# A change to a kernel

A Trainium2 kernel in Tile for eight cores. Each change is traced through the code before it is run; then its result is given, and at the end why.

## The inputs

From the reference program:

~~~python
D_MODEL = 4096
BATCH = 1
SEQ = 256
DEPTH = 1
MIX_W = D_MODEL
HEAD_DIM = 128
ATTN_W = MIX_W // 2
CONV_W = MIX_W - ATTN_W
N_ATTN_HEADS = ATTN_W // HEAD_DIM
N_CONV_GROUPS = CONV_W // HEAD_DIM
BLOCK = 256
TOPK = 3
QCHUNK = 32
CONV_WIDTH = 3
NUM_BUCKETS = 32
MAX_DISTANCE = 128
EPS = 1e-6
PROJ_W = 4 * ATTN_W + 4 * CONV_W
kernel_name = "hymba_moba_shortconv_t5bias"
_drawn_inputs = setup_float32
def setup_float32(seed: int = 0) -> dict:
    key = jax.random.key(0)
    ks = jax.random.split(key, 8)
    x = jax.random.normal(ks[0], (BATCH, SEQ, D_MODEL), jnp.float32)
    norm_gain = 1.0 + 0.02 * jax.random.normal(ks[1], (DEPTH, D_MODEL), jnp.float32)
    w_in = jax.random.normal(ks[2], (DEPTH, D_MODEL, PROJ_W), jnp.float32) * D_MODEL ** -0.5
    conv_w = jax.random.normal(ks[3], (DEPTH, CONV_WIDTH, CONV_W), jnp.float32) * CONV_WIDTH ** -0.5
    w_out = jax.random.normal(ks[4], (DEPTH, ATTN_W + CONV_W, D_MODEL), jnp.float32) * (ATTN_W + CONV_W) ** -0.5
    rel_bias = 0.5 * jax.random.normal(ks[5], (NUM_BUCKETS, N_ATTN_HEADS), jnp.float32)
    final_gain = 1.0 + 0.02 * jax.random.normal(ks[6], (D_MODEL,), jnp.float32)
    return {"x": x, "norm_gain": norm_gain, "w_in": w_in, "conv_w": conv_w,
            "w_out": w_out, "rel_bias": rel_bias, "final_gain": final_gain}
def setup_float32(seed=0):
    import zlib
    import numpy as np
    out = dict(_drawn_inputs(seed))
    spreads = {}
    factors = {'norm_gain': 3.477, 'final_gain': 7.926, 'rel_bias': 5.913}
    for name, (base, spread) in spreads.items():
        noise = np.random.default_rng([zlib.crc32(name.encode()), seed]).standard_normal(out[name].shape)
        drawn = base * np.exp(spread * noise) if base else spread * noise
        out[name] = jnp.asarray(drawn.astype(out[name].dtype))
    for name, factor in factors.items():
        out[name] = (out[name] * factor).astype(out[name].dtype)
    return out
def setup_inputs():
    return {k: jnp.asarray(v).astype(jnp.bfloat16) for k, v in setup_float32(0).items()}
~~~

## The kernel

This version passes the check below.

~~~python
import math
import numpy as np
import concourse.bass as bass
from concourse import mybir
from concourse.masks import make_identity
AX = ("core_a", "core_b", "hbm")
F32 = mybir.dt.float32
U16 = mybir.dt.uint16
BF = mybir.dt.bfloat16
ALU = mybir.AluOpType
ACT = mybir.ActivationFunctionType
EPS = 1e-6
D = 4096
NEG = -1e30
def input_shard_spec():
    return {
        "w_out": (None, None, AX),
        "conv_w": (None, None, AX),
        "rel_bias": (None, AX),
        "final_gain": (AX,),
    }
def _bucket(n):
    n = np.maximum(n, 0)
    nf = np.maximum(n, 1).astype(np.float32)
    large = 16 + (np.log(nf / np.float32(16)) / np.float32(math.log(8.0)) * np.float32(16)).astype(np.int32)
    return np.where(n < 16, n, np.minimum(large, 31))
def _onehot():
    t = np.zeros((33, 384), np.float32)
    for i in range(384):
        d = 255 - i
        if d >= 0:
            t[int(_bucket(np.array([d]))[0]), i] = 1.0
        else:
            t[32, i] = 1.0
    return t
def kernel(tc, ins, outs):
    nc = tc.nc
    import ml_dtypes
    x = ins["x"][0, :, :]
    w_in = ins["w_in"][0, :, :].rearrange("(j p e) (s c) -> p j e s c", p=128, e=2, s=8)
    w_out = ins["w_out"][0, :, :].rearrange("(kt p) c -> p kt c", p=128)
    out = outs[0]
    onehot_d = nc.inline_tensor(_onehot().astype(ml_dtypes.bfloat16), name="onehot_tab")
    with (
        tc.sbuf_pool(name="const", bufs=1) as cst,
        tc.sbuf_pool(name="xp", bufs=1) as xp,
        tc.sbuf_pool(name="wp", bufs=16) as wp,
        tc.sbuf_pool(name="wk", bufs=1) as wk,
        tc.psum_pool(name="ps", bufs=1) as ps,
        tc.tile_pool(name="dr", bufs=1, space=bass.MemoryType.DRAM) as dr,
    ):
        def bank(tag, shape=None, dtype=F32):
            return ps.tile(shape or [128, 512], dtype, name=f"ps_{tag}", tag=tag)
        ev_a = wk.tile([128, 8, 512], BF, name="ev_a")
        ev_c = [wk.tile([128, 8, 256], BF, name=f"ev_c{i}") for i in range(2)]
        CUT = ((0, 384), (384, 512))
        ev_t = [[wk.tile([128, 8, (384, 132)[i]], U16, name=f"ev_t{t}{i}") for i in range(2)] for t in range(2)]
        lands = [ev_a, ev_c[0], ev_c[1]] + ev_t[0] + ev_t[1]
        ET = mybir.EngineType
        with (
            tc.collective(replica_groups=[list(range(8))], shared_outs=[e[:] for e in lands], sems=7) as cc,
            tc.manual_schedule(engines={ET.PE, ET.Activation, ET.DVE, ET.SP}),
        ):
            sem_a, sem_c0, sem_c1 = cc.sems[:3]
            sem_t = cc.sems[3:]
            def gather(dst, src, sem):
                inc = cc.remote_dma_broadcast_einops(dst[:], src[:], remote_sem=sem, repeat="R p f -> S p R f")
                cc.wait_inc(sem, inc, acquire=[dst[:]])
            x_sb = [xp.tile([128, 2, 256], BF, name=f"x{j}") for j in range(16)]
            def load_x(eng, j):
                eng.dma_start(out=x_sb[j][:], in_=x[:, j * 256:(j + 1) * 256].rearrange("(t p) c -> p t c", p=128))
            load_x(nc.scalar, 0)
            ng_r = cst.tile([16, 256], BF, name="ng_r")
            nc.scalar.dma_start(out=ng_r[:], in_=ins["norm_gain"][0, :].rearrange("(a b) -> a b", b=256))
            load_x(nc.scalar, 1)
            pid = nc.sync.partition_id()
            w1 = []
            for j in range(16):
                wt = wp.tile([128, 2, 4, 256], BF, name="w", tag="w")
                for a in range(2):
                    if j == 0 and a == 0:
                        for hf in (slice(0, 2), slice(2, 4)):
                            nc.sync.dma_start(out=wt[:, a, hf], in_=w_in[:, j, a, hf, bass.ds(pid * 256, 256)])
                        continue
                    nc.sync.dma_start(out=wt[:, a], in_=w_in[:, j, a, 0:4, bass.ds(pid * 256, 256)])
                    if a == 0 and 0 < j < 15:
                        load_x(nc.sync, j + 1)
                w1.append(wt)
            zeros = cst.tile([128, 512], BF, name="zeros")
            nc.vector.memset(zeros[:], 0.0)
            ones_f = cst.tile([128, 128], F32, name="ones_f")
            nc.vector.memset(ones_f[:], 1.0)
            epst = cst.tile([128, 1], F32, name="epst")
            nc.vector.memset(epst[:], EPS)
            ident = cst.tile([128, 128], BF, name="ident")
            make_identity(nc, ident[:])
            identf = cst.tile([128, 128], F32, name="identf")
            make_identity(nc, identf[:])
            warm = cst.tile([128, 1], F32, name="warm")
            nc.scalar.activation(warm[:], epst[:], ACT.Sqrt)
            tab = cst.tile([33, 2], BF, name="tab")
            nc.vector.memset(tab[32:33, :], NEG)
            nc.scalar.dma_start(out=tab[0:32, :], in_=ins["rel_bias"][:, :])
            oh = cst.tile([33, 384], BF, name="oh")
            nc.scalar.dma_start(out=oh[:], in_=onehot_d[:, :])
            cw_r = cst.tile([6, 128], BF, name="cw_r")
            nc.scalar.dma_start(out=cw_r[:], in_=ins["conv_w"][0, :, :].rearrange("j (i c) -> (j i) c", c=128))
            fg = cst.tile([128, 512], BF, name="fg")
            nc.scalar.dma_start(out=fg[:], in_=ins["final_gain"][:].rearrange("(o c) -> o c", o=1).broadcast_to([128, 512]))
            wm = bank("b0")
            def spin(n, cols):
                for _ in range(n):
                    nc.tensor.matmul(wm[:, 0:cols], zeros[:, 0:128], zeros[:, 0:cols], start=True, stop=True)
            spin(5, 512)
            pg = bank("b1", [128, 16], F32)
            nc.tensor.transpose(pg[:], ng_r[:].bitcast(F32), identf[0:16, 0:16])
            gT = cst.tile([128, 32], F32, name="gT")
            nc.vector.tensor_copy(gT[:], pg[:].bitcast(BF))
            q_ps = bank("a0")
            k_ps = bank("a1")
            v_ps = bank("a2")
            z_ps = bank("a3")
            ssq = cst.tile([128, 16, 2], F32, name="ssq")
            xT = []
            def transp(j):
                tp = bank("b2" if j % 2 == 0 else "b3", [128, 2, 128], F32)
                for t in range(2):
                    nc.tensor.transpose(tp[:, t, :], x_sb[j][:, t, :].bitcast(F32), identf[:])
                xt = xp.tile([128, 2, 256], BF, name=f"xT{j}")
                tv = tp[:].bitcast(BF).rearrange("p t (c e) -> p e (t c)", e=2)
                if j == 0:
                    for a in range(2):
                        nc.vector.tensor_scalar(out=xt[:, a, :], in0=tv[:, a, :], scalar1=gT[:, a:a + 1], scalar2=None, op0=ALU.mult)
                else:
                    nc.vector.tensor_tensor(out=xt[:], in0=tv, in1=gT[:, 2 * j:2 * j + 2].unsqueeze(2).to_broadcast([128, 2, 256]), op=ALU.mult)
                xT.append(xt)
                for t in range(2):
                    sq = wk.tile([128, 256], BF, name="sqj", tag="sqj", bufs=2)
                    nc.scalar.activation(sq[:], x_sb[j][:, t, :], ACT.Square, accum_out=ssq[:, j, t:t + 1])
            def mm1(j):
                xt, wt = xT[j], w1[j]
                for a in range(2):
                    kt = 2 * j + a
                    st, sp = kt == 0, kt == 31
                    for s, p in ((0, q_ps), (1, k_ps), (3, z_ps)):
                        for i in range(2):
                            nc.tensor.matmul(p[:, i * 256:(i + 1) * 256], wt[:, a, s, i * 128:(i + 1) * 128], xt[:, a, :], start=st and i == 0, stop=sp and i == 1, skip_group_check=True)
                    for t in range(2):
                        nc.tensor.matmul(v_ps[:, t * 256:(t + 1) * 256], xt[:, a, t * 128:(t + 1) * 128], wt[:, a, 2, :], start=st and t == 0, stop=sp and t == 1, skip_group_check=True)
            def conv_taps():
                pc = bank("b1", [128, 6], BF)
                nc.tensor.transpose(pc[:], cw_r[:], ident[0:6, 0:6])
                nc.vector.tensor_copy(cw[:], pc[:])
                nc.vector.tensor_copy(tabb[:], tab[:].unsqueeze(2).to_broadcast([33, 2, 128]))
            def bias_row(h):
                rp = bank("b0" if h == 0 else "b1", [128, 384])
                nc.tensor.matmul(rp[:], tabb[:, h, :], oh[:], start=True, stop=True)
                nc.vector.tensor_copy(rs[:, h, :], rp[:])
                nc.scalar.dma_start(out=skew[h, :].rearrange("(p c) -> p c", c=384), in_=rs[:, h, :])
            def load_bias():
                for h in range(2):
                    nc.scalar.dma_start(out=bias[:, h, :], in_=skew[h, 127:127 + 128 * 383].rearrange("(p c) -> p c", c=383)[:, 0:256])
            cw = cst.tile([128, 6], F32, name="cw")
            tabb = cst.tile([33, 2, 128], BF, name="tabb")
            rs = cst.tile([128, 2, 384], BF, name="rs")
            skew = dr.tile([2, 128 * 384], BF, name="skew")
            bias = cst.tile([128, 2, 256], BF, name="bias")
            rstd = cst.tile([128, 2], F32, name="rstd")
            rb = cst.tile([128, 256], F32, name="rb")
            rbh = cst.tile([128, 256], F32, name="rbh")
            rbq = cst.tile([128, 256], F32, name="rbq")
            transp(0)
            spin(7, 128)
            for j in range(16):
                if j < 15:
                    transp(j + 1)
                if j == 4:
                    conv_taps()
                if j in (5, 6):
                    bias_row(j - 5)
                if j == 8:
                    load_bias()
                if j == 15:
                    tot = cst.tile([128, 2], F32, name="tot")
                    nc.vector.tensor_reduce(out=tot[:], in_=ssq[:].rearrange("p j t -> p t j"), axis=mybir.AxisListType.X, op=ALU.add)
                    nc.scalar.activation(rstd[:], tot[:], ACT.Sqrt, scale=1.0 / D, bias=epst[:])
                    nc.scalar.activation(warm[:], rstd[:, 0:1], ACT.Exp)
                    nc.vector.reciprocal(rstd[:], rstd[:])
                mm1(j)
            w2 = {}
            for s in (7, 6, 4, 5):
                for c in range(4):
                    wt = wp.tile([128, 8, 256], BF, name="w", tag="w")
                    j0 = 8 * (c // 2)
                    nc.sync.dma_start(out=wt[:], in_=w_in[:, j0:j0 + 8, c % 2, s, bass.ds(pid * 256, 256)])
                    w2[s, c] = wt
            wo = []
            for c in range(8):
                wt = xp.tile([128, 4, 512], BF, name=f"wo{c}")
                nc.sync.dma_start(out=wt[:], in_=w_out[:, 4 * c:4 * c + 4, :])
                wo.append(wt)
            xres = xp.tile([128, 2, 512], BF, name="xres")
            nc.sync.dma_start(out=xres[:], in_=x.rearrange("(t p) c -> p t c", p=128)[:, :, bass.ds(pid * 512, 512)])
            rbp = bank("b0", [128, 256])
            for t in range(2):
                dg = cst.tile([128, 128], F32, name=f"dg{t}")
                nc.vector.tensor_scalar(out=dg[:], in0=identf[:], scalar1=rstd[:, t:t + 1], scalar2=None, op0=ALU.mult)
                nc.tensor.matmul(rbp[:, t * 128:(t + 1) * 128], ones_f[:], dg[:], start=True, stop=True, skip_group_check=True)
            nc.vector.tensor_copy(rb[:], rbp[:])
            nc.scalar.mul(rbq[:], rbp[:], 128 ** -0.5)
            nc.scalar.mul(rbh[:], rbp[:], 0.5)
            def bc(tile):
                return tile[:].unsqueeze(1).to_broadcast([128, 2, 256])
            def v3(p):
                return p[:].rearrange("p (i c) -> p i c", i=2)
            def proj(p, s, i, alone=False):
                for kt in range(32):
                    c, jj = kt // 8, kt % 8
                    nc.tensor.matmul(
                        p[:, i * 256:(i + 1) * 256], w2[s, c][:, jj, i * 128:(i + 1) * 128], xT[8 * (c // 2) + jj][:, c % 2, :],
                        start=kt == 0 and (alone or i == 0), stop=kt == 31 and (alone or i == 1), skip_group_check=True)
            qT = wk.tile([128, 2, 256], BF, name="qT")
            kT = wk.tile([128, 2, 256], BF, name="kT")
            vS = wk.tile([128, 2, 256], BF, name="vS")
            zh = wk.tile([128, 2, 256], F32, name="zh")
            th = wk.tile([128, 2, 256], F32, name="th", tag="th")
            sz = wk.tile([128, 2, 256], F32, name="sz")
            nc.vector.tensor_tensor(out=qT[:], in0=v3(q_ps), in1=bc(rbq), op=ALU.mult)
            nc.vector.tensor_tensor(out=kT[:], in0=v3(k_ps), in1=bc(rb), op=ALU.mult)
            for t in range(2):
                nc.scalar.mul(vS[:, t, :], v_ps[:, t * 256:(t + 1) * 256], rstd[:, t:t + 1])
            nc.vector.tensor_tensor(out=zh[:], in0=v3(z_ps), in1=bc(rbh), op=ALU.mult)
            zc_ps = bank("b1")
            proj(zc_ps, 7, 0)
            mix_a = wk.tile([128, 512], BF, name="mix_a")
            p_sb = [wk.tile([128, 384], BF, name=f"p{h}") for h in range(2)]
            pT = [wk.tile([128, 384], BF, name=f"pT{h}") for h in range(2)]
            for h in range(2):
                s_ps = bank("a0" if h == 0 else "a1", [128, 384])
                nc.tensor.matmul(s_ps[:, 0:128], qT[:, h, 0:128], kT[:, h, 0:128], start=True, stop=False, skip_group_check=True)
                nc.tensor.matmul(s_ps[:, 128:384], qT[:, h, 128:256], kT[:, h, :], start=False, stop=False, skip_group_check=True)
                nc.tensor.matmul(s_ps[:, 0:128], ident[:], bias[:, h, 128:256], start=False, stop=False, skip_group_check=True)
                nc.tensor.matmul(s_ps[:, 128:384], ident[:], bias[:, h, :], start=False, stop=True, skip_group_check=True)
                for t in range(2):
                    sl = slice(0, 128) if t == 0 else slice(128, 384)
                    nm = wk.tile([128, 1], F32, name=f"nm{h}{t}")
                    sm = wk.tile([128, 1], F32, name=f"sm{h}{t}")
                    nc.vector.reduce_max(nm[:], s_ps[:, sl], axis=mybir.AxisListType.X, negate=True)
                    nc.scalar.activation(p_sb[h][:, sl], s_ps[:, sl], ACT.Exp, bias=nm[:], accum_out=sm[:])
                    nc.vector.reciprocal(sm[:], sm[:])
                    nc.vector.tensor_scalar(out=p_sb[h][:, sl], in0=p_sb[h][:, sl], scalar1=sm[:], scalar2=None, op0=ALU.mult)
            proj(zc_ps, 7, 1)
            zch = wk.tile([128, 2, 256], F32, name="zch")
            zct = wk.tile([128, 2, 256], F32, name="zct")
            g1 = wk.tile([128, 2, 256], F32, name="g1")
            nc.scalar.activation(th[:], zh[:], ACT.Tanh)
            nc.vector.scalar_tensor_tensor(out=sz[:], in0=th[:], scalar=1.0, in1=zh[:], op0=ALU.add, op1=ALU.mult)
            c_ps = bank("b2")
            proj(c_ps, 6, 0)
            pt_ps = bank("a2", [128, 2, 384], BF)
            for h in range(2):
                for i in range(3):
                    nc.tensor.transpose(pt_ps[:, h, i * 128:i * 128 + 128], p_sb[h][:, i * 128:(i + 1) * 128], ident[:])
            for h in range(2):
                nc.vector.tensor_copy(pT[h][:], pt_ps[:, h, :])
            nc.vector.tensor_tensor(out=zch[:], in0=v3(zc_ps), in1=bc(rbh), op=ALU.mult)
            nc.scalar.activation(zct[:], zch[:], ACT.Tanh)
            nc.scalar.activation(warm[:], rstd[:, 0:1], ACT.Sqrt)
            nc.vector.scalar_tensor_tensor(out=g1[:], in0=zct[:], scalar=1.0, in1=zch[:], op0=ALU.add, op1=ALU.mult)
            nc.vector.tensor_tensor(out=g1[:], in0=g1[:], in1=bc(rb), op=ALU.mult)
            proj(c_ps, 6, 1)
            o_ps = bank("a3", [128, 2, 256])
            for h in range(2):
                nc.tensor.matmul(o_ps[:, h, :], vS[:, 0, h * 128:(h + 1) * 128], pT[h][:, 0:256], start=h == 0, stop=False, skip_group_check=True)
                nc.tensor.matmul(o_ps[:, h, 128:256], vS[:, 1, h * 128:(h + 1) * 128], pT[h][:, 256:384], start=False, stop=h == 1, skip_group_check=True)
            nc.vector.tensor_tensor(out=mix_a[:].rearrange("p (h c) -> p h c", h=2), in0=o_ps[:], in1=sz[:], op=ALU.mult)
            gather(ev_a, mix_a, sem_a)
            c1 = wk.tile([128, 2, 256], F32, name="c1")
            nc.vector.tensor_tensor(out=c1[:], in0=v3(c_ps), in1=bc(rb), op=ALU.mult)
            nc.vector.tensor_tensor(out=c1[:], in0=c1[:], in1=bc(rb), op=ALU.mult)
            hc_ps = bank("b3")
            for i in range(2):
                proj(hc_ps, 4, i)
            u = wk.tile([128, 2, 258], F32, name="u")
            nc.vector.memset(u[:, :, 0:2], 0.0)
            nc.vector.tensor_tensor(out=u[:, :, 2:258], in0=v3(hc_ps), in1=c1[:], op=ALU.mult)
            y = wk.tile([128, 2, 256], F32, name="y")
            for i in range(2):
                nc.vector.tensor_scalar(out=y[:, i, :], in0=u[:, i, 0:256], scalar1=cw[:, i:i + 1], scalar2=None, op0=ALU.mult)
                for jj in (1, 2):
                    nc.vector.scalar_tensor_tensor(out=y[:, i, :], in0=u[:, i, jj:jj + 256], scalar=cw[:, 2 * jj + i:2 * jj + i + 1], in1=y[:, i, :], op0=ALU.mult, op1=ALU.add)
            nc.vector.tensor_tensor(out=y[:], in0=y[:], in1=g1[:], op=ALU.mult)
            mix_c = [wk.tile([128, 256], BF, name=f"mix_c{i}") for i in range(2)]
            for i in range(2):
                bp = bank("b0" if i == 0 else "b1")
                proj(bp, 5, i, True)
                nc.vector.tensor_tensor(out=mix_c[i][:], in0=bp[:, i * 256:(i + 1) * 256], in1=y[:, i, :], op=ALU.mult)
                gather(ev_c[i], mix_c[i], (sem_c0, sem_c1)[i])
            def outp(p, t, lo, n):
                nc.tensor.matmul(p, ident[:], xres[:, t, lo:lo + n], start=True, stop=False, skip_group_check=True)
                for kt in range(32):
                    r, i = (kt % 16) // 2, kt % 2
                    if kt < 16:
                        lhs, row = ev_a[:, r, i * 256 + t * 128:i * 256 + (t + 1) * 128], kt
                    else:
                        i, r = (kt - 16) // 8, kt % 8
                        lhs, row = ev_c[i][:, r, t * 128:(t + 1) * 128], 16 + 2 * r + i
                    nc.tensor.matmul(p, lhs, wo[row // 4][:, row % 4, lo:lo + n], start=False, stop=kt == 31, skip_group_check=True)
            junk = wk.tile([128, 384], BF, name="junk")
            snd = [[wk.tile([128, (384, 132)[i]], U16, name=f"snd{t}{i}") for i in range(2)] for t in range(2)]
            def part(t, i):
                lo, hi = CUT[i]
                n = hi - lo
                oo = bank(f"a{2 * t + i}", [128, n])
                outp(oo[:], t, lo, n)
                nc.scalar.activation(junk[:, 0:n], oo[:], ACT.Square, accum_out=snd[t][1][:, 128 + 2 * i:130 + 2 * i].bitcast(F32))
                nc.vector.tensor_tensor(out=snd[t][i][:, 0:n].bitcast(BF), in0=oo[:], in1=fg[:, lo:hi], op=ALU.mult)
                gather(ev_t[t][i], snd[t][i], sem_t[2 * t + i])
            def finish(t, cuts):
                fs = wk.tile([128, 1], F32, name=f"fs{t}")
                nc.vector.tensor_reduce(out=fs[:], in_=ev_t[t][1][:, :, 128:132].bitcast(F32), axis=mybir.AxisListType.XY, op=ALU.add)
                nc.scalar.activation(fs[:], fs[:], ACT.Sqrt, scale=1.0 / D, bias=epst[:])
                nc.vector.reciprocal(fs[:], fs[:])
                for r0, r1, eng in cuts:
                    n = r1 - r0
                    res = wp.tile([128, 4, 512], BF, name="w", tag="w")
                    for i in range(2):
                        lo, hi = CUT[i]
                        src = ev_t[t][i][:, r0:r1, 0:hi - lo].bitcast(BF)
                        if eng is nc.vector:
                            nc.vector.tensor_scalar(out=res[:, 0:n, lo:hi], in0=src, scalar1=fs[:], scalar2=None, op0=ALU.mult)
                        else:
                            nc.scalar.mul(res[:, 0:n, lo:hi], src, fs[:])
                    (nc.sync if eng is nc.vector else nc.scalar).dma_start(
                        out=out[0, t * 128:(t + 1) * 128, 512 * r0:512 * r1].rearrange("p (r c) -> p r c", c=512), in_=res[:, 0:n, :])
            part(0, 0)
            part(0, 1)
            part(1, 0)
            finish(0, ((0, 3, nc.vector), (3, 6, nc.vector), (6, 8, nc.scalar)))
            part(1, 1)
            finish(1, ((0, 1, nc.vector), (1, 3, nc.vector), (6, 8, nc.scalar), (3, 6, nc.vector)))
~~~

## The check

Each version is built for the chip and then run in the instruction-level simulator with its race detector on. The run must end, and the outputs must be finite and agree with the reference within bounds. A version can fail by a data race, a semaphore race, a deadlock, NaN or inf, wrong values, a read of memory that it has not written, or a refusal by the build. The simulator fills memory that was never written with NaN and refuses most reads of bytes that still belong to an earlier tile. Tile gives a tile its slot at its first write; tiles of one tag take their slots in the order in which the code first writes them, while other ready work may be reordered; a deadlock over slots is found when the kernel is built.

## Change 1, to the kernel above

~~~diff
--- before.py
+++ after.py
@@ -159,12 +159,14 @@
                 nc.scalar.dma_start(out=skew[h, :].rearrange("(p c) -> p c", c=384), in_=rs[:, h, :])
             def load_bias():
                 for h in range(2):
-                    nc.scalar.dma_start(out=bias[:, h, :], in_=skew[h, 127:127 + 128 * 383].rearrange("(p c) -> p c", c=383)[:, 0:256])
+                    band = skew[h, 127:127 + 128 * 383].rearrange("(p c) -> p c", c=383)
+                    nc.scalar.dma_start(out=bias[:, h, 0:128], in_=band[:, 128:256])
+                    nc.scalar.dma_start(out=bias[:, h, 128:384], in_=band[:, 0:256])
             cw = cst.tile([128, 6], F32, name="cw")
             tabb = cst.tile([33, 2, 128], BF, name="tabb")
             rs = cst.tile([128, 2, 384], BF, name="rs")
             skew = dr.tile([2, 128 * 384], BF, name="skew")
-            bias = cst.tile([128, 2, 256], BF, name="bias")
+            bias = cst.tile([128, 2, 384], BF, name="bias")
             rstd = cst.tile([128, 2], F32, name="rstd")
             rb = cst.tile([128, 256], F32, name="rb")
             rbh = cst.tile([128, 256], F32, name="rbh")
@@ -238,15 +240,15 @@
             for h in range(2):
                 s_ps = bank("a0" if h == 0 else "a1", [128, 384])
                 nc.tensor.matmul(s_ps[:, 0:128], qT[:, h, 0:128], kT[:, h, 0:128], start=True, stop=False, skip_group_check=True)
-                nc.tensor.matmul(s_ps[:, 128:384], qT[:, h, 128:256], kT[:, h, :], start=False, stop=False, skip_group_check=True)
-                nc.tensor.matmul(s_ps[:, 0:128], ident[:], bias[:, h, 128:256], start=False, stop=False, skip_group_check=True)
-                nc.tensor.matmul(s_ps[:, 128:384], ident[:], bias[:, h, :], start=False, stop=True, skip_group_check=True)
+                nc.tensor.matmul(s_ps[:, 128:384], qT[:, h, 128:256], kT[:, h, :], start=False, stop=True, skip_group_check=True)
+                lg = wk.tile([128, 384], F32, name=f"lg{h}")
+                nc.vector.tensor_tensor(out=lg[:], in0=s_ps[:], in1=bias[:, h, :], op=ALU.add)
                 for t in range(2):
                     sl = slice(0, 128) if t == 0 else slice(128, 384)
                     nm = wk.tile([128, 1], F32, name=f"nm{h}{t}")
                     sm = wk.tile([128, 1], F32, name=f"sm{h}{t}")
-                    nc.vector.reduce_max(nm[:], s_ps[:, sl], axis=mybir.AxisListType.X, negate=True)
-                    nc.scalar.activation(p_sb[h][:, sl], s_ps[:, sl], ACT.Exp, bias=nm[:], accum_out=sm[:])
+                    nc.vector.reduce_max(nm[:], lg[:, sl], axis=mybir.AxisListType.X, negate=True)
+                    nc.scalar.activation(p_sb[h][:, sl], lg[:, sl], ACT.Exp, bias=nm[:], accum_out=sm[:])
                     nc.vector.reciprocal(sm[:], sm[:])
                     nc.vector.tensor_scalar(out=p_sb[h][:, sl], in0=p_sb[h][:, sl], scalar1=sm[:], scalar2=None, op0=ALU.mult)
             proj(zc_ps, 7, 1)
@@ -296,8 +298,9 @@
                 proj(bp, 5, i, True)
                 nc.vector.tensor_tensor(out=mix_c[i][:], in0=bp[:, i * 256:(i + 1) * 256], in1=y[:, i, :], op=ALU.mult)
                 gather(ev_c[i], mix_c[i], (sem_c0, sem_c1)[i])
-            def outp(p, t, lo, n):
-                nc.tensor.matmul(p, ident[:], xres[:, t, lo:lo + n], start=True, stop=False, skip_group_check=True)
+            def outp(p, t, lo, n, resid):
+                if resid:
+                    nc.tensor.matmul(p, ident[:], xres[:, t, lo:lo + n], start=True, stop=False, skip_group_check=True)
                 for kt in range(32):
                     r, i = (kt % 16) // 2, kt % 2
                     if kt < 16:
@@ -305,14 +308,19 @@
                     else:
                         i, r = (kt - 16) // 8, kt % 8
                         lhs, row = ev_c[i][:, r, t * 128:(t + 1) * 128], 16 + 2 * r + i
-                    nc.tensor.matmul(p, lhs, wo[row // 4][:, row % 4, lo:lo + n], start=False, stop=kt == 31, skip_group_check=True)
+                    nc.tensor.matmul(p, lhs, wo[row // 4][:, row % 4, lo:lo + n], start=kt == 0 and not resid, stop=kt == 31, skip_group_check=True)
             junk = wk.tile([128, 384], BF, name="junk")
             snd = [[wk.tile([128, (384, 132)[i]], U16, name=f"snd{t}{i}") for i in range(2)] for t in range(2)]
             def part(t, i):
                 lo, hi = CUT[i]
                 n = hi - lo
                 oo = bank(f"a{2 * t + i}", [128, n])
-                outp(oo[:], t, lo, n)
+                resid = t == 1 and i == 1
+                outp(oo[:], t, lo, n, resid)
+                if not resid:
+                    hs = wk.tile([128, n], F32, name=f"hs{t}{i}")
+                    nc.vector.tensor_tensor(out=hs[:], in0=oo[:], in1=xres[:, t, lo:hi], op=ALU.add)
+                    oo = hs
                 nc.scalar.activation(junk[:, 0:n], oo[:], ACT.Square, accum_out=snd[t][1][:, 128 + 2 * i:130 + 2 * i].bitcast(F32))
                 nc.vector.tensor_tensor(out=snd[t][i][:, 0:n].bitcast(BF), in0=oo[:], in1=fg[:, lo:hi], op=ALU.mult)
                 gather(ev_t[t][i], snd[t][i], sem_t[2 * t + i])
@@ -335,7 +343,7 @@
                         out=out[0, t * 128:(t + 1) * 128, 512 * r0:512 * r1].rearrange("p (r c) -> p r c", c=512), in_=res[:, 0:n, :])
             part(0, 0)
             part(0, 1)
+            finish(0, ((0, 2, nc.vector), (2, 4, nc.vector), (6, 8, nc.scalar), (4, 6, nc.vector)))
             part(1, 0)
-            finish(0, ((0, 3, nc.vector), (3, 6, nc.vector), (6, 8, nc.scalar)))
             part(1, 1)
-            finish(1, ((0, 1, nc.vector), (1, 3, nc.vector), (6, 8, nc.scalar), (3, 6, nc.vector)))
+            finish(1, ((0, 1, nc.vector), (1, 3, nc.vector), (6, 8, nc.scalar), (3, 4, nc.vector), (4, 6, nc.vector)))
~~~

### Trace

1. Hunks in order.
- Hunk 1: `load_bias` issues two DMAs per head in place of one; `bias` grows from [128, 2, 256] to [128, 2, 384] BF in `cst`.
- Hunk 2: in the score loop both `ident`/`bias` matmuls go; new `lg{h}` [128, 384] F32 in `wk`; the max and Exp read `lg`; banks a0 and a1.
- Hunk 3: `outp` gains `resid`; the residual matmul and, in hunk 4, the `start` flag depend on it.
- Hunk 4: `part` adds `hs{t}{i}` F32 in `wk` for three of the four parts, and rebinds `oo`.
- Hunk 5: `finish(0, ...)` moves ahead of `part(1, 0)` with 4 cuts instead of 3; `finish(1, ...)` has 5 instead of 4; pool tag "w" serves the `res` tiles.

2. Bias layout. Query half t=0 formerly added `bias[:, h, 128:256]` to keys 0:128, and t=1 added columns 0:256 to its 256 keys. Now `bias[:, h, 0:128]` takes `band[:, 128:256]` and `bias[:, h, 128:384]` takes `band[:, 0:256]`. So `lg[:, 0:128]` gets the former t=0 slice and `lg[:, 128:384]` the former t=1 slice. Both DMAs fill all 384 columns for h=0 and h=1. The skew slice has 128*383 elements from 127, ending at 127+49024=49151, inside 49152. The values agree, and every column has a writer before `lg`.

3. Score accumulation: does dropping two matmuls leave stale bits? For h=0, the first matmul with `start=True` clears the bits of bank a0 and writes 0:128. The second has `start=False` on 128:384, where bits are clear, so it overwrites. The Trainium skill states in its PSUM page that a `first_mm` matmul clears the whole 2 KiB bank and a later one without it overwrites where the bit is clear. h=1 repeats this in a1. All 384 columns are defined. The stop flag is now on the second matmul; columns 0:128 never carried a stop before either, and the page says that `last_mm` has no effect.

4. Operands of the `lg` add: one input in PSUM (`s_ps`, F32), one in SBUF (`bias`, BF), output F32 in SBUF. VectorE may read one PSUM tensor, so it is legal. The mask is -1e30 added in F32, finite; the row maximum comes from an unmasked key, and Exp of the masked entries is 0. No NaN arises there.

5. `outp` flags. For `part(0, 0)`, `resid` is False: kt=0 has `start=True`, kt=1 and kt=16 accumulate, kt=31 has `stop=True`. For `part(1, 1)`, `resid` is True: the identity matmul starts and kt=0 has `start=False`. One group per bank each time: a0, a1, a2, a3. The residual is added exactly once in every part.

6. `part` after the rebind: `hs = oo + xres[:, t, lo:hi]`, shapes [128, 384] for i=0 and [128, 128] for i=1. `xres` is loaded by SP much earlier. ACT squares `hs` into `junk[:, 0:n]` with the accumulator in `snd[t][1][:, 128 + 2 * i:130 + 2 * i]`, and VectorE multiplies `hs` by `fg`. Both reads follow the write of `hs`. Sums and values equal the former ones.

7. Could the earlier `finish(0)` hang? Its reads need the arrivals for `sem_t[0]` and `sem_t[1]`, fed by `part(0, 0)` and `part(0, 1)`, both in front of it. On VectorE it now stands before the `hs` add of `part(1, 0)`, so that part waits for remote data, but no core's first two sends depend on `part(1, 0)`. Every core runs the same order, so no cycle forms in the printed lines. Where the waits for the counts of `wait_inc` are placed is inside the builder and not printed.

8. Cuts and slots. `finish(0)` covers 0:2, 2:4, 6:8, 4:6; `finish(1)` covers 0:1, 1:3, 6:8, 3:4, 4:6. Each is 0:8 once. Tag "w" has 16 slots: 16 `w1`, 16 `w2`, now 9 `res`. The nine reuse slots of s=7 (4), s=6 (4) and the first of s=4, all read by `proj` before the parts. Nothing there waits on a later reader.

9. Is there room for the new tiles? Bytes per partition, small tiles padded to 32. Growth: `bias` 512, `lg` 2*1536=3072, `hs` 1536+512+1536=3584; 7168 in all. The names differ and the pools have `bufs=1`, so each has its own slot.
- `cst`: zeros 1024, ones_f 512, ident 256, identf 512, oh 768, cw_r 256, fg 1024, ng_r 512, gT 128, ssq 128, tabb 512, rs 1536, bias 1536, rb/rbh/rbq 3072, dg 1024, and epst, warm, tab, cw, rstd, tot 192. Sum 12992.
- `xp`: x 16384, xT 16384, wo 32768, xres 2048. Sum 67584.
- `wp`: 16*4096 = 65536.

10. `wk`, continued: ev_a 8192, ev_c 8192, ev_t 2*(6144+2112)=16512, sqj 1024, qT/kT/vS 3072, zh/th/sz 6144, mix_a 1024, p 1536, pT 1536, nm and sm 256, zch/zct/g1 6144, c1 2048, u 2080, y 2048, mix_c 1024, junk 768, snd 2*(768+288)=2112, fs 64. That is 63776 before the change; with `lg` and `hs` it is 70432.

11. Total: 12992+67584+65536+70432 = 216544. The Trainium skill's page on SBUF gives 224 KiB active per partition on trn2, less 16 KiB of DMA descriptor scratch: 208 KiB = 212992. The new total exceeds that by 3552. The passing version, 7168 smaller, stands at 209376 and leaves 3616, which is consistent with its build. Padding barely matters: dropping all of it removes only a few hundred bytes. `th` and `sqj` carry explicit tags and are counted once and twice.

12. Could something shared reduce the sum? In this kernel sharing needs equal tags; `lg0`, `lg1`, `hs00`, `hs01`, `hs10` are separate names, as the `x{j}` are for 16 live tiles in a `bufs=1` pool. The four SBUF pools are open together in one `with`, so none returns its space to another. The overrun stands.

13. Weighing. The arithmetic of bias, residual, cuts and order holds by steps 2 to 8. The space overrun arises at build, ahead of any simulated instruction, and on every schedule. The remaining doubt is whether the allocator's limit is exactly 212992 bytes: with the scratch not reserved, 229376 would hold everything and the version would pass. The forecast is a refusal by the build for lack of SBUF space.

Verdict before the run: the build refuses it (chance of passing: 22 in 100).

### Result

The version was refused by the build.

~~~text
ValueError: Not enough space for pool "wk" with 68.78125 kb per partition, max_allocated=0 in MemoryType.SB. There was 65.15625 kb per partition left
Pool allocated at kernel.py:61
~~~

## Trying a fix

Steps 9 to 11 found this. The message's 68.78125 kb is step 10's 70432 bytes for `wk`; 65.15625 kb is 66720, so 3712 are missing, 160 more than step 11 has. Step 12 notes the separate tags; `lg` and `hs`, never needed together, can share one.

~~~diff
--- before.py
+++ after.py
@@ -242,5 +242,5 @@
                 nc.tensor.matmul(s_ps[:, 0:128], qT[:, h, 0:128], kT[:, h, 0:128], start=True, stop=False, skip_group_check=True)
                 nc.tensor.matmul(s_ps[:, 128:384], qT[:, h, 128:256], kT[:, h, :], start=False, stop=True, skip_group_check=True)
-                lg = wk.tile([128, 384], F32, name=f"lg{h}")
+                lg = wk.tile([128, 384], F32, name=f"lg{h}", tag="rowsum")
                 nc.vector.tensor_tensor(out=lg[:], in0=s_ps[:], in1=bias[:, h, :], op=ALU.add)
                 for t in range(2):
@@ -319,5 +319,5 @@
                 outp(oo[:], t, lo, n, resid)
                 if not resid:
-                    hs = wk.tile([128, n], F32, name=f"hs{t}{i}")
+                    hs = wk.tile([128, n], F32, name=f"hs{t}{i}", tag="rowsum")
                     nc.vector.tensor_tensor(out=hs[:], in0=oo[:], in1=xres[:, t, lo:hi], op=ALU.add)
                     oo = hs
~~~

One 1536-byte slot replaces 6656 bytes, so `wk` needs 65312 of 66720 and 1408 remain. Each first write waits only for readers earlier in the code: the reciprocal in front of `lg1` already needs the last Exp of `lg0`, and `hs` follows the same order, so no slot deadlock should arise. The smaller `hs01` fits the larger slot. The residual risk is a fault in the moved `finish(0, ...)` or the new cuts, which has not been simulated yet. Chance of passing: 88 in 100.

The patched version passed the check.

The run confirms that one shared slot brings `wk` within its space, with no slot deadlock and no fault from the moved `finish(0, ...)` or the new cuts; the patched version was not run on a chip. The patch cures the fault for the check. It adds a tag to two lines of the change, keeps the rest as it is and gives up only separate slots: `hs01` and `hs10` each wait for the previous tile's Square and product.

## Why change 1 failed

The deciding rule is that `wk` must fit in what the pools opened with it leave, and that every separate tag, placed without `offset=`, takes its own `bufs` slots. The first half comes from the message, the second from the language of pools. Before the change `wk` took 63776 bytes of an implied 67232, and that margin of 3456 protected these lines.

On a chip. The build refuses this version, so no program exists and nothing reaches a chip.

The trace in hindsight. The verdict before the run was right. Steps 9 to 12 decided it. Step 11's overrun holds, but its two margins are false: "exceeds that by 3552" should be 3712, and "leaves 3616" should be 3456. The printed shapes do give the trace's 146112 for the other pools; where the 160 bytes between the counts go is not printed. Step 13's open doubt is settled: 229376 bytes were not available. Step 7 left the placement of the waits for `wait_inc` open; the call declares the count and itself holds no engine. Its finding of no cycle in the printed lines stands, and the patched version keeps that order.

To carry over. When a change adds separately tagged tiles to a pool, or widens tiles, in a nearly full SBUF, add up each pool in bytes, `bufs` slots for each tag, and compare it with what the pools opened before it leave. Check too whether newcomers that are never live together could share one tag, or a dead tile's tag could hold them.
